# A change to a kernel

A Trainium2 kernel in raw Bass. Each change is traced through the code before it is run; then its result is given, and at the end why.

## The inputs

From the reference program:

~~~python
D_MODEL = 1024
BATCH = 1
SEQ = 512
DEPTH = 1
SSM_WIDTH = 512
SSM_GROUP = 16
SSM_GROUPS = SSM_WIDTH // SSM_GROUP
SSM_STATE = 64
DT_MIN = 0.001
DT_MAX = 0.1
N_HEADS = 8
N_KV_HEADS = 2
HEAD_DIM = 64
Q_PER_KV = N_HEADS // N_KV_HEADS
ATTN_WIDTH = N_HEADS * HEAD_DIM
KV_WIDTH = N_KV_HEADS * HEAD_DIM
WINDOW = 128
BLOCK = 128
SPLITS = (SSM_WIDTH,
          SSM_WIDTH + ATTN_WIDTH,
          SSM_WIDTH + ATTN_WIDTH + KV_WIDTH,
          SSM_WIDTH + ATTN_WIDTH + 2 * KV_WIDTH,
          SSM_WIDTH + ATTN_WIDTH + 2 * KV_WIDTH + D_MODEL)
IN_COLS = SSM_WIDTH + ATTN_WIDTH + 2 * KV_WIDTH + 2 * D_MODEL
N_GROUPS = 4
EXPERTS_PER_GROUP = 4
N_EXPERTS = N_GROUPS * EXPERTS_PER_GROUP
TOP_K = 2
D_EXPERT = 256
EPS = 1e-6
NEG = -1e30
kernel_name = "hybrid_s5_swa_sink_hmoe"
~~~

The reference program's inputs, by name, type and shape:

~~~text
x: float32 [1, 512, 1024]
norm_mix: float32 [1, 1024]
w_in: float32 [1, 1024, 3328]
ssm_lam_re: float32 [1, 32, 64]
ssm_lam_im: float32 [1, 32, 64]
ssm_log_dt: float32 [1, 32]
ssm_b_re: float32 [1, 32, 64, 16]
ssm_b_im: float32 [1, 32, 64, 16]
ssm_c_re: float32 [1, 32, 16, 64]
ssm_c_im: float32 [1, 32, 16, 64]
ssm_d: float32 [1, 512]
w_ssm_glu_val: float32 [1, 512, 1024]
w_ssm_glu_gate: float32 [1, 512, 1024]
q_norm: float32 [1, 64]
k_norm: float32 [1, 64]
attn_sinks: float32 [1, 8]
w_attn_up: float32 [1, 512, 1024]
w_out: float32 [1, 1024, 1024]
norm_ffn: float32 [1, 1024]
w_coarse: float32 [1, 1024, 4]
w_fine: float32 [1, 1024, 16]
w_expert_up: float32 [1, 16, 1024, 512]
w_expert_down: float32 [1, 16, 256, 1024]
~~~

## The kernel

This version passes the check below. Parts that the changes do not touch are left out, as marked.

~~~python
import math
from contextlib import ExitStack
import concourse.bass as bass
from concourse import mybir
F32 = mybir.dt.float32
F32R = mybir.dt.float32r
I32 = mybir.dt.int32
U32 = mybir.dt.uint32
ALU = mybir.AluOpType
ACT = mybir.ActivationFunctionType
AX_X = mybir.AxisListType.X
P = 128
# ... lines 13 to 19 left out
def hybrid_layer(nc, x, norm_mix, w_in, lam_re, lam_im, log_dt, b_re, b_im, c_re, c_im, d_skip,
                 w_glu_val, w_glu_gate, q_norm, k_norm, sinks, w_attn_up, w_out, norm_ffn,
                 w_coarse, w_fine, w_up, w_down, out):
    SEQ, D = x.shape[1], x.shape[2]
    DC = D // P
    TT = SEQ // P
# ... lines 26 to 29 left out
    ST = GROUPS * STATE // P
    SPC = ST // CT_
    SUB = 4
    CH = SEQ // SUB
    TCH = 2 * GCH
    HEADS, HD = sinks.shape[1], q_norm.shape[1]
    KVH = 2
    QPK = HEADS // KVH
    AW = HEADS * HD
    KW = KVH * HD
    NG = w_coarse.shape[2]
    NE = w_fine.shape[2]
    EPG = NE // NG
    DE = w_down.shape[2]
    UP_N = 2 * DE
    CAP = P
    MORE = SEQ // CAP - 1
    EARLY = 2
    NQ = 2 * KVH * QPK // 2
    assert CH == P and TCH * SUB == P and SPC * TCH == P and HD * 2 == P and UP_N == 512
    h2_rows = nc.dram_tensor("h2_rows", [SEQ, D], F32, kind="Internal").ap()
    y_rows = nc.dram_tensor("y_rows", [NE * CAP, D], F32, kind="Internal").ap()
    y_all = nc.dram_tensor("y_all", [NE * SEQ, D], F32, kind="Internal").ap()
    with ExitStack() as ctx:
        def sb(name, shape, dt=F32):
            return ctx.enter_context(nc.sbuf_tensor(name, shape, dt))
        def sem(name):
            return ctx.enter_context(nc.semaphore(name))
        SLOT = DC * 512
        DOWN = 2 * D
# ... lines 60 to 66 stand in the diff
        arenas = [sb("arena_front", [P, n_front]), sb("arena_back", [P, sum(sizes.values()) - n_front])]
        at, off = {}, 0
        for name, n in sizes.items():
            at[name] = off
            off += n
        def part(name, start, size, /, **dims):
            o = at[name] + start
            v = arenas[0][:, o:o + size] if name in front else arenas[1][:, o - n_front:o - n_front + size]
            if dims:
                v = v.rearrange("row (%s) -> row %s" % (" ".join(dims), " ".join(dims)),
                                **{k: d for k, d in list(dims.items())[1:]})
            return v
        def rounded(name, where, start, shape):
            return nc.alloc_sbuf_tensor_at(name, shape, F32R, offset=arena_at + 4 * (at[where] + start))
        raw = [part("raw", s * PIECE, PIECE) for s in range(2)]
        places = [("pair", 0), ("pair", 2 * PIECE), ("ht", 0), ("ht", 2 * PIECE)]
        w_high = [rounded(f"w_high{s}", name, o, [P, PIECE]) for s, (name, o) in enumerate(places)]
        w_low = [rounded(f"w_low{s}", name, o + PIECE, [P, PIECE]) for s, (name, o) in enumerate(places)]
        h_high = rounded("h_high", "ht", 0, [P, DC, SEQ])
# ... lines 86 to 92 stand in the diff
        ffn_gain = part("kt", 0, D)
        x2 = part("uz", 0, SLOT, t=TT, d=D)
        ts_gate = part("gs", 0, SLOT, m=DC, t=SEQ)
        ta_gate = part("ga", 0, SLOT, m=DC, t=SEQ)
        uT = part("uz", 0, CT_ * 512, c=CT_, j=SUB, n=CH)
        zT = part("uz", 0, CT_ * 512, c=CT_, t=SEQ)
        qT = part("qy", 0, 4 * 512, h=4, t=SEQ)
        u4 = part("u4", 0, ST * CH, s=ST, n=CH)
        qk_raw = [part("att", 256 * i, 256, h=4, d=HD) for i in range(2)]
        qk_sq = [part("att", 512 + 256 * i, 256, h=4, d=HD) for i in range(2)]
        qk_nrm = [part("att", 1024 + 256 * i, 256, h=4, d=HD) for i in range(4)]
        v_tok = part("v", 0, TT * KW, t=TT, n=KW)
        kT = part("kt", 0, KVH * SEQ, g=KVH, t=SEQ)
        probs = [part("att", 1024 * i, 1024, h=QPK, k=2 * P) for i in range(2)]
        pT = part("att", 2048, 1024, f=2, h=QPK, q=P)
        def R(i):
            return part("att", i * P, P)[0:ST, :]
        o = 0
        ssm = {}
        for name, n in [("Bre", 512), ("Bim", 512), ("Cre", 512), ("Cim", 512), ("CL", 2 * SPC * (SUB + 1) * TCH), ("toep", 512), ("Ec", 512), ("Es", 512),
                        ("w1T", 1024), ("w1", 1024)] + [(f"t{i}", 512) for i in range(4)] + [("Sre", 512), ("Sim", 512)]:
            ssm[name] = (o, n)
            o += n
        def spart(name, start=0, size=None, /, **dims):
            return part("ssm", ssm[name][0] + start, size or ssm[name][1], **dims)
# ... lines 118 to 122 left out
        Ec, Es = spart("Ec", q=SPC, n=CH), spart("Es", q=SPC, n=CH)
        w1T = spart("w1T", f=2, q=SPC, n=P)
        w1 = spart("w1", f=2, q=SPC, i=SUB, c=TCH)
        tb = [spart(f"t{i}", q=SPC, n=CH) for i in range(4)]
# ... lines 127 to 138 stand in the diff
        ones = sb("ones", [P, P])
        slot_no = sb("slot_no", [P, CAP])
        neg_dist = sb("neg_dist", [P, 2 * P])
# ... lines 142 to 159 left out
        c_exp = part("ga", 0, 1024, f=2, c=CT_, g=2, p=STATE)
# ... lines 161 to 167 left out
        rt = part("att", 0, 12 * TT * NE, f=12, t=TT, e=NE)
        lg = part("att", 768, TT * (NG + NE), t=TT, n=NG + NE)
        rs_ = sb("rs_", [P, 16, TT])
        tg = rounded("tg", "att", 1024, [P, NE, TT, 4])
# ... lines 172 to 176 left out
        gate_all = sb("gate_all", [P, NE])
# ... lines 178 to 182 left out
        pj = [bank("pj0"), bank("pj1")]
        tp = [bank("tp0"), bank("tp1")]
        sc = [bank("sc0"), bank("sc1")]
        mb = [bank("m0"), bank("m1")]
# ... lines 187 to 191 left out
        ring_loaded = [sem(f"ring_loaded{s}") for s in range(4)]
        raw_loaded = [sem("raw_loaded0"), sem("raw_loaded1")]
        high_done, low_done_v, low_done_p = sem("high_done"), sem("low_done_v"), sem("low_done_p")
# ... lines 195 to 201 stand in the diff
        xn_done = sem("xn_done")
        hT_done = sem("hT_done")
        pj_full, tp_full = sem("pj_full"), sem("tp_full")
# ... lines 205 to 225 left out
        route_done, flag_done = sem("route_done"), sem("flag_done")
        dve_chain, act_chain, pool_chain = sem("dve_chain"), sem("act_chain"), sem("pool_chain")
        pick_done, idx_full, idx_done = (sem(n) for n in ("pick_done", "idx_full", "idx_done"))
# ... lines 229 to 234 stand in the diff
        rows_back = [sem(f"rows_back{t}") for t in range(TT)]
        idx_taken = sem("idx_taken")
        gather_turn = sem("gather_turn")
# ... lines 238 to 248 left out
        for i in range(2 * DC + 1):
# ... lines 250 to 255 left out
            if i % 2 == 1:
                tp_order += [("pt", i // 2, f) for f in range(2 if i // 2 >= KVH else 1)]
# ... lines 258 to 264 left out
        G0 = KV0 + 2 * KW
        pieces = [("in", 0), ("in", 256), ("in", KV0), ("in", SSM_W), ("in", SSM_W + 256)] + \
                 [("in", G0 + 256 * i) for i in range(DC)] + [("merge", P * m) for m in range(DC)] + \
                 [("out", 256 * i) for i in range(D // 256)]
        NP = len(pieces)
        P_U, P_QKV, P_G, P_M, P_OUT = 0, 2, 5, 5 + DC, 5 + 2 * DC
        NOUT = NP - P_OUT
        on_pool = [n for n in range(NP) if n == 0 or P_G <= n < P_M]
        on_dve = [n for n in range(NP) if n not in on_pool]
# ... lines 274 to 279 stand in the diff
            if n < P_QKV:
                eng.wait_ge(pj_full, pj_order.index(("u", 2 * n + 1)) + 1)
            elif n < P_G:
# ... lines 283 to 285 left out
            elif n < P_OUT:
                eng.wait_ge(mg_full, 3 * (n - P_M + 1))
            else:
                eng.wait_ge(pj_full, n_pj + NOUT * (TT - 1) + n - P_OUT + 1)
# ... lines 290 to 296 left out
        def split_high(n):
            nc.scalar.wait_ge(raw_loaded[n % 2], piece_loads(n))
            if n >= P_OUT + 2:
                piece_used(nc.scalar, P_OUT - 1)
# ... lines 301 to 303 left out
            nc.scalar.activation(w_high[split_place(n)][:, 0:z], raw[n % 2][:, 0:z], ACT.Copy).then_inc(high_done, 1)
        def split_low(eng, n):
            eng.wait_ge(high_done, n + 1)
            z = piece_size(n)
# ... lines 308 to 313 stand in the diff
            return [w[split_place(n)][:, 0:z].rearrange(pat, **dims) for w in (w_high, w_low)]
        def merge_banks(m):
            return [pj[0], sc[0], mb[0]] if m % 2 == 0 else [pj[1], sc[1], mb[1]]
        def merge_tmp(m):
            return part("att", (m % 2) * 1536, 1536, f=3, t=SEQ)
# ... lines 319 to 323 left out
        def _(sp):
            for t in range(TT):
                sp.dma_start(x_in[:, t, :], x[0, t * P:(t + 1) * P, :]).then_inc(x_loaded[t], 16)
            def load_piece(n):
                kind, c0 = pieces[n]
                if n >= 2:
                    low_ready(sp, n - 2)
                done = raw_loaded[n % 2]
                if kind == "merge":
                    v = raw[n % 2][:, 0:1536].rearrange("p (f k n) -> p f k n", f=3, k=4)
                    for f, w in enumerate((w_glu_gate, w_glu_val, w_attn_up)):
                        sp.dma_start(v[:, f], w[0, :, c0:c0 + P].rearrange("(k p) n -> p k n", p=P)).then_inc(done, 16)
                else:
                    w = w_in if kind == "in" else w_out
                    sp.dma_start(raw[n % 2].rearrange("p (k n) -> p k n", k=DC),
# ... lines 339 to 341 left out
            for f, m in enumerate((b_re, b_im)):
                v = m[0].rearrange("(s g) p h -> g p s h", g=2)
                for gl in range(2):
                    sp.dma_start(b_raw[gl * STATE:(gl + 1) * STATE, f], v[gl]).then_inc(small_loaded, 16)
            for f, m in enumerate((c_re, c_im)):
                sp.dma_start(c_raw[:, f], m[0].rearrange("(c g) h p -> (g h) c p", c=CT_)).then_inc(small_loaded, 16)
            sp.dma_start(d_col[:], d_skip[0].rearrange("(k p) -> p k", p=P)).then_inc(small_loaded, 16)
            for h in range(2):
                sp.dma_start(qg[h * HD:(h + 1) * HD, 0:1], q_norm[0].rearrange("(p o) -> p o", o=1)).then_inc(small_loaded, 16)
                sp.dma_start(qg[h * HD:(h + 1) * HD, 1:2], k_norm[0].rearrange("(p o) -> p o", o=1)).then_inc(small_loaded, 16)
            sp.dma_start(sink[:], sinks[0:1, :].broadcast_to([P, HEADS])).then_inc(small_loaded, 16)
            sp.dma_start(rw[:, :, 0:NG], w_coarse[0].rearrange("(k p) n -> p k n", p=P)).then_inc(small_loaded, 16)
            sp.dma_start(rw[:, :, NG:NG + NE], w_fine[0].rearrange("(k p) n -> p k n", p=P)).then_inc(small_loaded, 16)
            load_piece(2)
            load_piece(3)
            sp.wait_ge(uT_done, CT_)
            for j in range(SUB):
                for q in range(SPC):
                    sp.dma_start(u4[j * TCH:(j + 1) * TCH, q::SPC, :],
                                 uT[q * TCH:(q + 1) * TCH, :, j, :]).then_inc(u4_loaded, 16)
            for n in range(4, NP):
                if n == P_OUT:
                    sp.wait_ge(zy_low, 2)
# ... lines 365 to 371 stand in the diff
                sp.dma_start(ring[e].rearrange("p (k n) -> p k n", k=DC),
                             w_up[0, e].rearrange("(k p) n -> p k n", p=P)).then_inc(ring_loaded[e], 16)
            with sp.Fori(0, NE // 4 - 1) as i:
                for r in range(4):
                    sp.wait_ge(up_full, i * 4 + (r + 1))
                    sp.dma_start(ring[r].rearrange("p (k n) -> p k n", k=DC),
# ... lines 378 to 385 stand in the diff
                with sp.Fori(0, MORE) as j:
                    with sp.Fori(0, NE) as e:
                        sp.wait_ge(o_dn, j * NE + e + 1)
                        sp.dma_start(ring[0].rearrange("p (k n) -> p k n", k=DC),
                                     w_up[0, bass.ds(e, 1)].rearrange("e (k p) n -> p (e k) n", p=P)).then_inc(o_w, 16)
                        sp.dma_start(down[0], w_down[0, bass.ds(e, 1)].rearrange("e (k p) n -> p (e k) n", p=P)).then_inc(o_w, 16)
            for t in range(TT):
                sp.wait_ge(sum_done, t + 1)
                sp.dma_start(out[0, t * P:(t + 1) * P, :], x2[:, t, :]).then_inc(out_stored, 16)
            sp.wait_ge(out_stored, 16 * TT)
            for b in range(2):
                sp.wait_ge(y_stored[b], 8 * NE)
            for t in range(TT):
                sp.wait_ge(h2_stored[t], 16)
        @block.gpsimd
        def _(g):
# ... lines 402 to 436 left out
            def rotations(c):
# ... lines 438 to 445 left out
                while m < CH // 2:
# ... lines 447 to 451 left out
                    g.tensor_tensor(Ec[:, :, 2 * m:2 * m + 1], tq[:, 0], tq[:, 1], ALU.subtract)
# ... lines 453 to 462 left out
                    g.tensor_tensor(Ec[:, :, m + 1:2 * m], tq[:, 0], tq[:, 1], ALU.subtract)
# ... lines 464 to 479 left out
            def gather(e2, e, n_free):
                if n_free is not None:
                    g.wait_ge(xt_full, n_free)
                g.tensor_copy(idx[:, e2:e2 + 1], idx_all[:, bass.ds(e, 1)]).then_inc(idx_taken, 1)
                g.wait_ge(idx_taken, e + 1)
# ... lines 485 to 497 stand in the diff
                        g.indirect_dma_start(gath[2 * t + k], None, rows,
                                             bass.IndirectOffsetOnAxis(dest[:, k, t:t + 1], 0)).then_inc(rows_back[t], 16)
            g.wait_ge(flag_done, 1)
            over = g.value_load(flag[0:1, 0:1], min_val=0, max_val=1)
            with g.If(over > 0):
                with g.Fori(0, MORE * NE) as b:
                    g.wait_ge(o_idx, b + 1)
                    g.sem_inc(gather_turn, 1)
                    g.indirect_dma_start(xg[0], None, h2_rows,
                                         bass.IndirectOffsetOnAxis(idx[:, 0:1], 0)).then_inc(o_gath, 16)
                g.wait_ge(o_st, 16 * MORE * NE)
                for b in range(2):
                    g.wait_ge(y_stored[b], 8 * NE)
                g.dma_start(y_all[0:NE * CAP, :], y_rows).then_inc(o_copy, 16)
                g.wait_ge(o_copy, 16)
                rows_of_tokens(y_all)
            with g.If(over < 1):
                for b in range(2):
                    g.wait_ge(y_stored[b], 8 * NE)
                g.wait_ge(dn_full, NE)
                rows_of_tokens(y_rows)
        @block.scalar
        def _(act):
# ... lines 521 to 523 left out
            act.dma_start(mix_gain, norm_mix[0:1, :].broadcast_to([P, D])).then_inc(mix_gain_loaded, 16)
# ... lines 525 to 528 left out
            act.activation(R(6), R(2), ACT.Exp, scale=float(SUB)).then_inc(prm_act, 1)
# ... lines 530 to 535 left out
            act.activation(R(8), R(9), ACT.Sin, scale=-1.0, bias=halfpi[0:ST, :]).then_inc(prm_act, 1)
            for n in range(2 * TT):
# ... lines 538 to 540 left out
                act.activation(h_high[:, 4 * f:4 * f + 4, t * P:(t + 1) * P], tp[b][:].rearrange("p (k n) -> p k n", k=4),
                               ACT.Copy).then_inc(h_high_done, 1)
                if n in (TT - 1, 2 * TT - 1):
                    split_high(n // TT)
            for c in range(CT_):
                n, b, _ = uses(pj_order, ("u", c))
                act.wait_ge(pj_full, n + 1)
                act.activation(uT[:, c].rearrange("p j n -> p n j"), pj[b][:].rearrange("p (n j) -> p n j", j=SUB),
                               ACT.Copy).then_inc(pj_free[b], 1)
# ... lines 550 to 553 left out
            for j in range(3 * TT):
# ... lines 555 to 559 left out
                act.activation(qk_sq[j % 2][:, 0:W // HD, :], pj[b][:, 0:W], ACT.Square).then_inc(qk_evac, 1)
                if j < TT:
                    act.activation(v_tok[:, j, :], pj[b][:, KW:2 * KW], ACT.Copy).then_inc(v_done, 1)
                act.activation(qk_raw[j % 2][:, 0:W // HD, :], pj[b][:, 0:W], ACT.Copy).then_inc(pj_free[b], 1)
                if j % TT == 0:
                    split_high(P_QKV + 1 + j // TT)
            for i in range(2 * DC + 1):
                if i < 2 * DC:
# ... lines 568 to 570 left out
                    act.activation(dst, pj[b][:], ACT.Tanh, scale=0.5).then_inc(pj_free[b], 1)
# ... lines 572 to 575 left out
                if i % 4 == 0 and i < 2 * DC:
# ... lines 577 to 579 left out
                    for f in range(2):
                        n, b, _ = uses(tp_order, ("w", c, f))
                        act.wait_ge(tp_full, n + 1)
                        act.activation(w1T[:, f], tp[b][:], ACT.Copy).then_inc(tp_free[b], 1)
# ... lines 584 to 598 left out
                if i % 2 == 0 and i >= 2:
# ... lines 600 to 603 left out
                    act.activation(qT[:, 2 * kv:2 * kv + 2, blk * P:(blk + 1) * P],
                                   pj[b][:, 0:2 * P].rearrange("p (h q) -> p h q", h=2), ACT.Copy).then_inc(pj_free[b], 1)
# ... lines 606 to 616 left out
                if i % 2 == 1:
# ... lines 618 to 620 left out
                    for f in range(2 if a >= KVH else 1):
                        n, b, _ = uses(tp_order, ("pt", a, f))
                        act.wait_ge(tp_full, n + 1)
                        act.activation(pT[:, f], tp[b][:], ACT.Copy).then_inc(tp_free[b], 1)
                        act.wait_ge(tp_free[b], uses(tp_order, ("pt", a, f))[2] + 1)
                        act.sem_inc(pT_done, 1)
                if i % 4 == 3:
                    c = i // 4
                    act.wait_ge(y_full, c + 1)
                    act.activation(tb[0], mb[0][:], ACT.Copy).then_inc(y_evac, 1)
                if i % 4 == 0 and i >= 4:
# ... lines 632 to 635 left out
                    act.activation(tb[2], tb[2], ACT.Tanh, scale=GELU_IN).then_inc(z_th, 1)
            act.wait_ge(av_done, NQ)
            piece_used(act, P_M - 1)
            act.activation(h_high[:, 4:8, :], qT, ACT.Copy).then_inc(zy_high, 1)
            act.wait_ge(z_done, CT_)
            act.activation(h_high[:, 0:4, :], zT, ACT.Copy).then_inc(zy_high, 1)
            def merged_high(m):
                act.wait_ge(merged_done, m + 1)
                act.activation(m_high[:, m, :], merge_tmp(m)[:, 1, :], ACT.Copy).then_inc(m_high_done, 1)
            for m in range(DC):
# ... lines 646 to 649 left out
                act.activation(merge_tmp(m)[:, 0, :], merge_banks(m)[0][:], ACT.Tanh, scale=0.25).then_inc(mg_act, 1)
# ... lines 651 to 653 left out
            for n in range(P_OUT + 1, NP):
                split_high(n)
            for t in range(TT):
                act.wait_ge(x2_done, NOUT * (t + 1))
                act.activation(part("att", t % 2 * D, D), x2[:, t, :], ACT.Square, accum_out=ssq[:, TT + t:TT + t + 1]).then_inc(sq_done, 1)
                if t:
                    act.wait_ge(n2_done, t)
# ... lines 661 to 697 stand in the diff
                for b in range(2):
                    act.wait_ge(y_stored[b], 8 * NE)
                with act.Fori(0, MORE) as j:
                    with act.Fori(0, NE) as e:
# ... lines 702 to 708 stand in the diff
                                           scale=gate[:, 0:1]).then_inc(o_y, 1)
                        act.wait_ge(o_y, (j * NE + e + 1) * 2)
                        act.dma_start(y_all[bass.ds((j + 1) * (NE * CAP) + e * CAP, CAP), :], y_out[0]).then_inc(o_st, 16)
                        act.wait_ge(o_st, (j * NE + e + 1) * 16)
        @block.vector
        def _(v):
# ... lines 715 to 727 left out
            def norm2(t):
                v.wait_ge(sq_done, TT + t + 1)
                mean_var(ssq[:, TT + t:TT + t + 1], D)
# ... lines 731 to 811 left out
            v.tensor_copy(prm[:], tp[b][:, 0:7 * ST].rearrange("p (f s) -> p f s", f=7)).then_inc(tp_free[b], 1)
# ... lines 813 to 857 left out
            for f, dst in enumerate((Cre, Cim)):
                n, b, used = uses(tp_order, ("ct", f))
                v.wait_ge(tp_full, n + 1)
                v.tensor_copy(dst, tp[b][:].rearrange("p (s c) -> p s c", c=TCH)).then_inc(tp_free[b], 1)
# ... lines 862 to 927 left out
            def softmax(a):
# ... lines 929 to 932 left out
                if a >= 2:
                    v.wait_ge(tp_full, uses(tp_order, ("pt", a - 2, 1 if (a - 2) >= KVH else 0))[0] + 1)
# ... lines 935 to 947 left out
                tt(st(2), snk, st(0), ALU.subtract).then_inc(m_ready, 1)
# ... lines 949 to 990 left out
            def gelu(c):
# ... lines 992 to 994 left out
                stt(f1, uc, d_col[:, c:c + 1], mb[1][:], ALU.mult, ALU.add).then_inc(yv_done, 1)
# ... lines 996 to 1032 left out
            tt(h_low[:, 4:8, :], qT, h_high[:, 4:8, :].bitcast(F32), ALU.subtract).then_inc(zy_low, 1)
            v.wait_ge(zy_high, 2)
            v.wait_ge(z_done, CT_)
            tt(h_low[:, 0:4, :], zT, h_high[:, 0:4, :].bitcast(F32), ALU.subtract).then_inc(zy_low, 1)
# ... lines 1037 to 1059 left out
            for t in range(TT):
                for p_ in range(NOUT):
                    n = NOUT * t + p_
                    v.wait_ge(pj_full, n_pj + n + 1)
                    xs = x2[:, t, p_ * 256:(p_ + 1) * 256]
                    stt(xs, pj[n % 2][:, 0:256], 0.5, xs, ALU.mult, ALU.add).then_inc(x2_done, 1)
# ... lines 1066 to 1086 left out
            tt(r(0, NG), coarse, bc(col(0), [P, TT, NG]), ALU.subtract).then_inc(r_dve, 1)
# ... lines 1088 to 1103 left out
            tt(s_(6), s_(2), s_(1), ALU.subtract).then_inc(r_dve, 1)
# ... lines 1105 to 1119 left out
            mark(tt(tg[:, :, :, 2], ev(r(8)), tg[:, :, :, 1].bitcast(F32), ALU.subtract))
            settle()
            v.wait_ge(lg_full, TT + 1)
            link(v.tensor_copy(r(10), sc[0][:, 0:TT * NE].rearrange("p (t e) -> p t e", t=TT)))
            link(ts(r(7), r(6), -float(4 * SEQ), float(4 * SEQ), ALU.mult, ALU.add))
            tt(pos[:].rearrange("p e t -> p t e"), r(10), r(7), ALU.add).then_inc(route_done, 1)
            v.wait_ge(route_done, 1)
            for e in range(NE):
                if e >= 2:
                    v.wait_ge(idx_full, e - 1)
                tt(pick[e % 2], bc(slot_no[:].rearrange("p (o n) -> p o n", o=1), [P, TT, CAP]),
                   bc(pos[:, e, :].rearrange("p (t o) -> p t o", o=1), [P, TT, CAP]), ALU.is_equal).then_inc(pick_done, 1)
                if e in (EARLY + 1, NE - 1):
                    k = 0 if e < NE - 1 else 1
                    lo, hi = (0, EARLY) if k == 0 else (EARLY, NE)
                    v.wait_ge(idx_full, hi)
# ... lines 1136 to 1153 stand in the diff
                link(tt(r(9), r(oh), r(10), ALU.mult))
                link(v.tensor_reduce(s_(12), r(9), AX_X, ALU.add))
                link(stt(s_(11), s_(11), float(CAP), s_(12), ALU.mult, ALU.add))
                for j in range(1, MORE + 1):
                    link(ts(s_(13), s_(12), float(j * CAP), float((NE - 1) * CAP), ALU.is_ge, ALU.mult))
                    link(tt(s_(11), s_(11), s_(13), ALU.add))
                link(v.tensor_copy(dest[:, k, :], s_(11)))
# ... lines 1161 to 1173 stand in the diff
                    v.wait_ge(y_stored[b], 8 * NE)
                with v.Fori(0, MORE) as j:
                    ts(pos[:], pos[:], float(-CAP), None, ALU.add).then_inc(o_pos, 1)
                    v.wait_ge(o_pos, j + 1)
                    v.sem_inc(gather_turn, 1)
                    with v.Fori(0, NE) as e:
                        tt(pick[0], bc(slot_no[:].rearrange("p (o n) -> p o n", o=1), [P, TT, CAP]),
                           bc(pos[:, bass.ds(e, 1), :].rearrange("p e (t o) -> p (e t) o", o=1), [P, TT, CAP]),
                           ALU.is_equal).then_inc(o_pick, 1)
                        v.wait_ge(o_idxf, j * NE + e + 1)
                        v.tensor_copy(idx[:, 0:1], sc[0][:, 128:129])
                        v.tensor_reduce(gate[:, 0:1], sc[0][:, 129:131], AX_X, ALU.add).then_inc(o_idx, 1)
                        v.wait_ge(o_xt, j * NE + e + 1)
                        for f in range(2):
                            v.tensor_copy(xgT[0][:, 4 * f:4 * f + 4, :], tp[f][:].rearrange("p (k n) -> p k n", k=4)
                                          ).then_inc(o_xtd, 1)
                        v.wait_ge(o_th, j * NE + e + 1)
                        stt(a1_e[0], th_e[0], 1.0, pj[0][:, 0:DE], ALU.add, ALU.mult).then_inc(o_act, 1)
                        v.wait_ge(o_act, (j * NE + e) * 2 + 1)
                        stt(act_e[0], a1_e[0], 0.5, pj[0][:, DE:UP_N], ALU.mult, ALU.mult).then_inc(o_act, 1)
# ... lines 1194 to 1203 left out
        def _(pe):
# ... lines 1205 to 1217 left out
            def product(dst, terms):
                for i, ((sh, sl), (mh, ml)) in enumerate(terms):
                    pe.matmul(dst, sh, mh, start=i == 0, stop=False)
                    pe.matmul(dst, sh, ml, start=False, stop=False)
                    ins = pe.matmul(dst, sl, mh, start=False, stop=i == len(terms) - 1)
                return ins
# ... lines 1224 to 1226 left out
            both = lambda hl, *ix: tuple(x[(slice(None),) + ix] for x in hl)
# ... lines 1228 to 1258 left out
            for j in range(3 * TT):
# ... lines 1260 to 1264 left out
                product(pj[b][:, 0:256], [(both(h_hl, k, tok), both(w, k, slice(None))) for k in range(DC)]).then_inc(pj_full, 1)
# ... lines 1266 to 1405 left out
            for t in range(TT):
                for p_ in range(NOUT):
                    if t == 0:
                        piece_ready(P_OUT + p_)
                    w = piece_w(P_OUT + p_, k=DC, n=256)
# ... lines 1411 to 1413 left out
                    product(pj[n % 2][:, 0:256], [(both(m_hl, k, slice(t * P, (t + 1) * P)), both(w, k, slice(None))) for k in range(DC)]
# ... lines 1415 to 1424 left out
            pe.matmul(sc[0][:, 0:TT * NE], before[:], flat(6), start=True, stop=False)
            pe.matmul(sc[0][:, 0:TT * NE], ones[:], flat(7), start=False, stop=True).then_inc(lg_full, 1)
            pe.matmul(mb[0][:, 0:NE], ones[:], cnt[:], start=True, stop=True).then_inc(lg_full, 1)
            pe.wait_ge(route_done, 1)
            for e in range(NE):
# ... lines 1430 to 1432 left out
                for t in range(TT):
                    ins = pe.matmul(sc[k][:, c0:c0 + 4], pick[e % 2][:, t, :], tg[:, e, t, :], start=t == 0, stop=t == TT - 1)
                ins.then_inc(idx_full, 1)
            def turn_rows(e4, e, n_rows):
                pe.wait_ge(gathered[e4 % 2], n_rows)
                for f in range(2):
                    if not (isinstance(e, int) and e == 0):
                        pe.wait_ge(xt_done, e * 2 + (f - 1))
# ... lines 1441 to 1454 stand in the diff
                pe.wait_ge(act_done, (e + 1) * 2)
                if not (isinstance(e, int) and e == 0):
                    pe.wait_ge(at_done, e)
# ... lines 1458 to 1474 stand in the diff
                    n4 = (e4 + 1) % 4
# ... lines 1476 to 1482 stand in the diff
                step(e, e, 0, first=e == 0)
            with pe.Fori(0, NE // 4 - 2) as i:
                for r in range(4):
                    step(r, i * 4 + (r + 4), i + 1)
# ... lines 1487 to 1493 stand in the diff
            over = pe.value_load(flag[0:1, 0:1], min_val=0, max_val=1)
            with pe.If(over > 0):
                w = ring[0].rearrange("p (k n) -> p k n", k=DC)
                with pe.Fori(0, MORE) as j:
                    with pe.Fori(0, NE) as e:
                        b = j * NE + e
                        pe.wait_ge(o_pick, b + 1)
                        for t in range(TT):
                            ins = pe.matmul(sc[0][:, 128:132], pick[0][:, t, :],
                                            tg[:, bass.ds(e, 1), t, :].rearrange("p e n -> p (e n)"), start=t == 0, stop=t == TT - 1)
                        ins.then_inc(o_idxf, 1)
                        pe.wait_ge(o_gath, (b + 1) * 16)
                        for k in range(DC):
                            ins = pe.transpose(tp[k // 4][:, (k % 4) * P:(k % 4 + 1) * P], xg[0][:, k * P:(k + 1) * P], ident[:])
# ... lines 1508 to 1510 left out
                        for k in range(DC):
                            ins = pe.matmul(pj[0][:], xgT[0][:, k, :], w[:, k, :], start=k == 0, stop=k == DC - 1)
                        ins.then_inc(o_up, 1)
                        pe.wait_ge(o_act, (b + 1) * 2)
                        for k in range(2):
                            ins = pe.transpose(sc[1][:, k * P:(k + 1) * P], act_e[0][:, k * P:(k + 1) * P], ident[:])
                        ins.then_inc(o_at, 1)
# ... lines 1518 to 1524 stand in the diff
        'w_out', 'norm_ffn', 'w_coarse', 'w_fine', 'w_expert_up', 'w_expert_down']
_OUTS = [((1, 512, 1024), 'float32')]
def kernel(**inputs):
# ... lines 1528 to 1544 left out
~~~

## The check

Each version is built for the chip and then run in the instruction-level simulator with its race detector on. The run must end, and the outputs must be finite and agree with the reference within bounds. A version can fail by a data race, a semaphore race, a deadlock, NaN or inf, wrong values, a read of memory that it has not written, or a refusal by the build. The simulator fills memory that was never written with NaN and refuses most reads of bytes that still belong to an earlier tile. The race detector takes semaphore waits and drains, with what follows from them, as order. Queue order serves between TensorE's matmuls and transposes, except in the row-tile case below; on another engine it does not order a compute instruction's write after an earlier compute instruction's read, whatever the distance. It also counts as data races, when nothing orders them, two engines on one PSUM bank and 32-partition quadrant, reads included; two matmuls from different row tiles of one tiling mode into one bank and quadrant; and two Pool instructions in which different Q7 cores both read or both write the same 16 partitions, the cores being counted from each operand's start partition. A wait on an engine's compute instruction covers its earlier compute instructions. Most reads of SBUF or PSUM bytes last written under another tensor's name are refused, padding included.

## Change 1, to the kernel above

~~~diff
--- before.py
+++ after.py
@@ -60,7 +60,7 @@
         SSM_FLOATS = 2 * 512 + 2 * 512 + 2 * SPC * (SUB + 1) * TCH + 512 + 2 * 512 + 2 * 512 + 2 * 512 + 6 * 512
         PIECE = DC * 256
         sizes = dict(raw=2 * PIECE, pair=4 * PIECE, ht=2 * SLOT, uz=CT_ * 512, qy=4 * 512, gs=SLOT, ga=SLOT, u4=ST * CH,
-                     att=3 * 1024, v=TT * KW, kt=KVH * SEQ, ssm=max(SSM_FLOATS, 4 * DOWN))
+                     att=3 * 1024, v=TT * KW, kt=KVH * SEQ, ssm=max(SSM_FLOATS, 4 * DOWN + 6 * 256))
         arena_at = (nc.sbuf_base + 31) // 32 * 32
         front = ("raw", "pair", "ht")
         n_front = sum(sizes[name] for name in front)
@@ -86,7 +86,10 @@
         h_low = rounded("h_low", "ht", SLOT, [P, DC, SEQ])
         m_high = rounded("m_high", "gs", 0, [P, DC, SEQ])
         m_low = rounded("m_low", "ga", 0, [P, DC, SEQ])
-        down = [part("ssm", s * DOWN, DOWN, k=2, n=D) for s in range(4)]
+        down = [part("ssm", s * DOWN, DOWN, k=2, n=D) for s in range(2)]
+        up_high = [rounded(f"up_high{s}", "gs", s * SLOT, [P, SLOT]) for s in range(2)]
+        down_high = [rounded(f"down_high{s}", "ssm", (2 + s) * DOWN, [P, DOWN]) for s in range(2)]
+        down_low = [rounded(f"down_low{s}", "ssm", s * DOWN, [P, DOWN]) for s in range(2)]
         x_in = part("gs", 0, SLOT, t=TT, d=D)
         xn = part("ga", 0, SLOT, t=TT, d=D)
         mix_gain = part("qy", 0, D)
@@ -127,12 +130,16 @@
         Sre, Sim = spart("Sre", q=SPC, n=CH), spart("Sim", q=SPC, n=CH)
         xg = [part("raw", D * i, D) for i in range(2)]
         xgT = [part("raw", 2 * D + D * i, D, k=DC, n=P) for i in range(2)]
-        y_out = [part("gs", D * i, D) for i in range(2)]
-        th_e = [part("gs", 2048 + 256 * i, 256) for i in range(2)]
-        a1_e = [part("gs", 2560 + 256 * i, 256) for i in range(2)]
-        act_e = [part("gs", 3072 + 256 * i, 256) for i in range(2)]
-        actT = [part("gs", 3584 + 256 * i, 256, k=2, n=P) for i in range(2)]
-        pick = [rounded(f"pick{i}", "u4", 512 * i, [P, TT, CAP])[:] for i in range(2)]
+        xt_high = [rounded("xt_high0", "raw", 2 * D, [P, DC, P]), rounded("xt_high1", "u4", 0, [P, DC, P])]
+        xt_low = [rounded("xt_low0", "raw", 3 * D, [P, DC, P]), rounded("xt_low1", "u4", D, [P, DC, P])]
+        y_out = [part("att", 1280 + D * i, D) for i in range(2)]
+        at_high = [rounded(f"at_high{i}", "att", 1280 + 2 * D + 512 * i, [P, 2, P]) for i in range(2)]
+        at_low = [rounded(f"at_low{i}", "att", 1280 + 2 * D + 512 * i + 256, [P, 2, P]) for i in range(2)]
+        actT = part("att", 1280 + 2 * D, 256, k=2, n=P)
+        th_e = [part("ssm", 4 * DOWN + 256 * i, 256) for i in range(2)]
+        a1_e = [part("ssm", 4 * DOWN + 512 + 256 * i, 256) for i in range(2)]
+        act_e = [part("ssm", 4 * DOWN + 1024 + 256 * i, 256) for i in range(2)]
+        pick = [rounded(f"pick{i}", "att", 1280 + 512 * i, [P, TT, CAP])[:] for i in range(2)]
         gath = [part("pair", D * i, D) for i in range(2 * TT)]
         ident = sb("ident", [P, P])
         before = sb("before", [P, P])
@@ -195,7 +202,7 @@
         h_high_done = sem("h_high_done")
         zy_high, zy_low = sem("zy_high"), sem("zy_low")
         m_high_done, m_low_done = sem("m_high_done"), sem("m_low_done")
-        down_loaded = [sem(f"down_loaded{s}") for s in range(4)]
+        down_loaded = [sem(f"down_loaded{s}") for s in range(2)]
         sq_done = sem("sq_done")
         var_done = sem("var_done")
         rstd_done = sem("rstd_done")
@@ -229,6 +236,9 @@
         gathered = [sem("gathered0"), sem("gathered1")]
         y_stored = [sem("y_stored0"), sem("y_stored1")]
         xt_full, xt_done, up_full, th_done, act_done = (sem(n) for n in ("xt_full", "xt_done", "up_full", "th_done", "act_done"))
+        up_high_done, first_low_done, up_low_done = sem("up_high_done"), sem("first_low_done"), sem("up_low_done")
+        down_high_done, down_low_done = sem("down_high_done"), sem("down_low_done")
+        xt_high_done, at_high_done = sem("xt_high_done"), sem("at_high_done")
         at_full, at_done, dn_full, y_scaled = (sem(n) for n in ("at_full", "at_done", "dn_full", "y_scaled"))
         o_pick, o_idxf, o_idx, o_gath, o_xt, o_xtd, o_up = (sem(n) for n in ("o_pick", "o_idxf", "o_idx", "o_gath", "o_xt", "o_xtd", "o_up"))
         o_th, o_act, o_at, o_atd, o_dn, o_y, o_st, o_w, o_pos, o_copy = (sem(n) for n in ("o_th", "o_act", "o_at", "o_atd", "o_dn", "o_y", "o_st", "o_w", "o_pos", "o_copy"))
@@ -274,6 +284,7 @@
         def split_place(n):
             return n % 2 if n < P_OUT + 2 else 2 + n % 2
         ring = [part(name, o, SLOT) for name, o in (places[split_place(P_OUT + e)] for e in range(4))]
+        up_low = [rounded(f"up_low{e}", *places[split_place(P_OUT + e)], [P, SLOT]) for e in range(4)]
         def piece_size(n):
             return 3 * 512 if pieces[n][0] == "merge" else PIECE
         def piece_used(eng, n):
@@ -308,6 +319,8 @@
             s = split_place(n)
             eng.tensor_tensor(w_low[s][:, 0:z], raw[n % 2][:, 0:z], w_high[s][:, 0:z].bitcast(F32), ALU.subtract
                               ).then_inc(low_done_p if n in on_pool else low_done_v, 1)
+        def half(h):
+            return slice(h * SLOT // 2, (h + 1) * SLOT // 2)
         def piece_w(n, /, **dims):
             z = piece_size(n)
             pat = "p (%s) -> p %s" % (" ".join(dims), " ".join(dims))
@@ -365,7 +378,7 @@
                     sp.dma_start(ffn_gain, norm_ffn[0:1, :].broadcast_to([P, D])).then_inc(ffn_gain_loaded, 16)
                     sp.dma_start(x2[:, :, :], x[0].rearrange("(t p) d -> p t d", p=P)).then_inc(x_again, 16)
                 load_piece(n)
-            for e in range(4):
+            for e in range(2):
                 sp.dma_start(down[e], w_down[0, e].rearrange("(k p) n -> p k n", p=P)).then_inc(down_loaded[e], 16)
             for e in range(4):
                 piece_used(sp, P_OUT + e)
@@ -378,8 +391,11 @@
                                  w_up[0, bass.ds(i * 4 + (r + 4), 1)].rearrange("e (k p) n -> p (e k) n", p=P)
                                  ).then_inc(ring_loaded[r], 16)
                     sp.wait_ge(dn_full, i * 4 + (r + 1))
-                    sp.dma_start(down[r], w_down[0, bass.ds(i * 4 + (r + 4), 1)].rearrange("e (k p) n -> p (e k) n", p=P)
-                                 ).then_inc(down_loaded[r], 16)
+                    sp.dma_start(down[r % 2], w_down[0, bass.ds(i * 4 + (r + 2), 1)].rearrange("e (k p) n -> p (e k) n", p=P)
+                                 ).then_inc(down_loaded[r % 2], 16)
+            for e in range(NE - 4, NE - 2):
+                sp.wait_ge(dn_full, e + 1)
+                sp.dma_start(down[e % 2], w_down[0, e + 2].rearrange("(k p) n -> p k n", p=P)).then_inc(down_loaded[e % 2], 16)
             sp.wait_ge(flag_done, 1)
             over = sp.value_load(flag[0:1, 0:1], min_val=0, max_val=1)
             with sp.If(over > 0):
@@ -485,13 +501,27 @@
                 g.sem_inc(gather_turn, 1)
                 g.indirect_dma_start(xg[e2], None, h2_rows,
                                      bass.IndirectOffsetOnAxis(idx[:, e2:e2 + 1], 0)).then_inc(gathered[e2], 16)
+            for h in range(2):
+                g.wait_ge(up_high_done, h + 1)
+                g.tensor_tensor(up_low[0][:, half(h)], ring[0][:, half(h)], up_high[0][:, half(h)].bitcast(F32), ALU.subtract
+                                ).then_inc(first_low_done, 1)
+            def low_down(e2, e):
+                g.wait_ge(down_high_done, e + 1)
+                g.tensor_tensor(down_low[e2][:], down[e2].rearrange("p k n -> p (k n)"), down_high[e2][:].bitcast(F32), ALU.subtract
+                                ).then_inc(down_low_done, 1)
             g.wait_ge(idx_done, 1)
             gather(0, 0, None)
             gather(1, 1, None)
             g.wait_ge(idx_done, 2)
-            with g.Fori(0, NE // 2 - 1) as i:
+            gather(0, 2, 2)
+            gather(1, 3, 4)
+            low_down(0, 0)
+            with g.Fori(0, NE // 2 - 2) as i:
                 for r in range(2):
-                    gather(r, i * 2 + (r + 2), i * 4 + 2 * (r + 1))
+                    gather(r, i * 2 + (r + 4), i * 4 + 2 * (r + 3))
+                    low_down(1 - r, i * 2 + (r + 1))
+            for e in range(NE - 3, NE):
+                low_down(e % 2, e)
             def rows_of_tokens(rows):
                 for t in range(TT):
                     for k in range(2):
@@ -661,37 +691,68 @@
                     act.dma_start(h2_rows[(t - 1) * P:t * P, :], xg[(t - 1) % 2]).then_inc(h2_stored[t - 1], 16)
             act.wait_ge(n2_done, TT)
             act.dma_start(h2_rows[(TT - 1) * P:, :], xg[(TT - 1) % 2]).then_inc(h2_stored[TT - 1], 16)
+            def high_up(e4, e, rnd, h):
+                if h == 0:
+                    act.wait_ge(ring_loaded[e4], rnd * 16 + 16)
+                    if not (isinstance(e, int) and e < 2):
+                        act.wait_ge(up_full, e - 1)
+                act.activation(up_high[e4 % 2][:, half(h)], ring[e4][:, half(h)], ACT.Copy).then_inc(up_high_done, 1)
+            def high_down(e4, e, rnd):
+                act.wait_ge(down_loaded[e4 % 2], rnd * 32 + (e4 // 2 * 16 + 16))
+                if not (isinstance(e, int) and e < 2):
+                    act.wait_ge(dn_full, e - 1)
+                act.activation(down_high[e4 % 2][:], down[e4 % 2].rearrange("p k n -> p (k n)"), ACT.Copy).then_inc(down_high_done, 1)
+            def high_rows(e4, e):
+                for f in range(2):
+                    act.wait_ge(xt_full, e * 2 + (f + 1))
+                    act.activation(xt_high[e4 % 2][:, 4 * f:4 * f + 4, :], tp[f][:].rearrange("p (k n) -> p k n", k=4),
+                                   ACT.Copy).then_inc(xt_high_done, 1)
+            def high_act(e4, e):
+                act.wait_ge(at_full, e + 1)
+                act.activation(at_high[e4 % 2][:], sc[1][:, 0:2 * P].rearrange("p (k n) -> p k n", k=2), ACT.Copy).then_inc(at_high_done, 1)
+            def rows_out(e4, e, n_store):
+                b = e4 % 2
+                if n_store is not None:
+                    act.wait_ge(y_stored[b], n_store)
+                act.wait_ge(dn_full, e + 1)
+                for h in range(2):
+                    act.activation(y_out[b][:, h * 512:(h + 1) * 512], mb[h][:], ACT.Copy,
+                                   scale=gate_all[:, bass.ds(e, 1)]).then_inc(y_scaled, 1)
+                act.wait_ge(y_scaled, (e + 1) * 2)
+                act.dma_start(y_rows[bass.ds(e * CAP, CAP), :], y_out[b]).then_inc(y_stored[b], 16)
+            def step(r, e, rnd, before=True, two_before=True, last=False):
+                n4, nrnd = (r + 1) % 4, (rnd if r < 3 else rnd + 1)
+                if not last:
+                    high_up(n4, e + 1, nrnd, 0)
+                if two_before:
+                    n_store = None if isinstance(e, int) and e < 4 else rnd * 32 + (r // 2 * 16 - 32)
+                    rows_out((r + 2) % 4, e - 2, n_store)
+                if not last:
+                    high_up(n4, e + 1, nrnd, 1)
+                act.wait_ge(up_full, e + 1)
+                act.activation(th_e[r % 2], pj[r % 2][:, 0:DE], ACT.Tanh, scale=0.5).then_inc(th_done, 1)
+                if before:
+                    high_act((r + 3) % 4, e - 1)
+                if not last:
+                    high_rows(n4, e + 1)
+                high_down(r, e, rnd)
+            high_up(0, 0, 0, 0)
+            high_up(0, 0, 0, 1)
             act.wait_ge(r_dve, 1)
             act.activation(rt[:, 0, :, 0:NG], rt[:, 0, :, 0:NG], ACT.Exp).then_inc(r_act, 1)
             act.wait_ge(r_dve, 2)
             act.activation(rs_[:, 6, :], rs_[:, 6, :], ACT.Exp).then_inc(r_act, 1)
-            def up_part(e4, n):
-                act.wait_ge(up_full, n)
-                b = e4 % 2
-                act.activation(th_e[b], pj[b][:, 0:DE], ACT.Tanh, scale=0.5).then_inc(th_done, 1)
-            def down_part(e4, e, n_at, n_dn, n_store):
-                b = e4 % 2
-                act.wait_ge(at_full, n_at)
-                act.activation(actT[b], sc[1][:, 0:2 * P], ACT.Copy).then_inc(at_done, 1)
-                if n_store is not None:
-                    act.wait_ge(y_stored[b], n_store)
-                act.wait_ge(dn_full, n_dn)
-                for h in range(2):
-                    act.activation(y_out[b][:, h * 512:(h + 1) * 512], mb[h][:], ACT.Copy,
-                                   scale=gate_all[:, bass.ds(e, 1)]).then_inc(y_scaled, 1)
-                act.wait_ge(y_scaled, n_dn * 2)
-                act.dma_start(y_rows[bass.ds(e * CAP, CAP), :], y_out[b]).then_inc(y_stored[b], 16)
-            up_part(0, 1)
-            for e in range(1, 3):
-                up_part(e, e + 1)
-                down_part(e - 1, e - 1, e, e, None)
-            up_part(3, 4)
-            down_part(2, 2, 3, 3, 16)
-            with act.Fori(0, NE // 4 - 1) as i:
+            high_rows(0, 0)
+            for e in range(4):
+                step(e, e, 0, before=e >= 1, two_before=e >= 2)
+            with act.Fori(0, NE // 4 - 2) as i:
                 for r in range(4):
-                    up_part(r, i * 4 + (r + 5))
-                    down_part((r + 3) % 4, i * 4 + (r + 3), i * 4 + (r + 4), i * 4 + (r + 4), (i * 2 + (r + 3) // 2) * 16)
-            down_part(3, NE - 1, NE, NE, 16 * ((NE - 1) // 2))
+                    step(r, i * 4 + (r + 4), i + 1)
+            for e in range(NE - 4, NE):
+                step(e % 4, e, e // 4, last=e == NE - 1)
+            rows_out(2, NE - 2, 8 * NE - 16)
+            high_act(3, NE - 1)
+            rows_out(3, NE - 1, 8 * NE - 16)
             act.wait_ge(flag_done, 1)
             over = act.value_load(flag[0:1, 0:1], min_val=0, max_val=1)
             with act.If(over > 0):
@@ -702,7 +763,7 @@
                         act.wait_ge(o_up, j * NE + e + 1)
                         act.activation(th_e[0], pj[0][:, 0:DE], ACT.Tanh, scale=0.5).then_inc(o_th, 1)
                         act.wait_ge(o_at, j * NE + e + 1)
-                        act.activation(actT[0], sc[1][:, 0:2 * P], ACT.Copy).then_inc(o_atd, 1)
+                        act.activation(actT, sc[1][:, 0:2 * P].rearrange("p (k n) -> p k n", k=2), ACT.Copy).then_inc(o_atd, 1)
                         act.wait_ge(o_dn, j * NE + e + 2)
                         for h in range(2):
                             act.activation(y_out[0][:, h * 512:(h + 1) * 512], mb[h][:], ACT.Copy,
@@ -1136,18 +1197,37 @@
                     got = sc[k][:, 128:128 + 4 * (hi - lo)].rearrange("p (e n) -> p e n", n=4)
                     v.tensor_copy(idx_all[:, lo:hi], got[:, :, 0])
                     v.tensor_reduce(gate_all[:, lo:hi], got[:, :, 1:3], AX_X, ALU.add).then_inc(idx_done, 1)
-            def rows_turned(e4, n):
+            def low_rows(e4, e):
                 for f in range(2):
-                    v.wait_ge(xt_full, n * 2 + (f - 1))
-                    v.tensor_copy(xgT[e4 % 2][:, 4 * f:4 * f + 4, :], tp[f][:].rearrange("p (k n) -> p k n", k=4)
-                                  ).then_inc(xt_done, 1)
-            def swiglu(e4, n):
+                    v.wait_ge(xt_high_done, e * 2 + (f + 1))
+                    fs = (slice(None), slice(4 * f, 4 * f + 4), slice(None))
+                    tt(xt_low[e4 % 2][fs], tp[f][:].rearrange("p (k n) -> p k n", k=4), xt_high[e4 % 2][fs].bitcast(F32),
+                       ALU.subtract).then_inc(xt_done, 1)
+            def low_up(e4, e, h):
+                v.wait_ge(up_high_done, e * 2 + (h + 1))
+                tt(up_low[e4][:, half(h)], ring[e4][:, half(h)], up_high[e4 % 2][:, half(h)].bitcast(F32), ALU.subtract
+                   ).then_inc(up_low_done, 1)
+            def low_act(e4, e):
+                v.wait_ge(at_high_done, e + 1)
+                tt(at_low[e4 % 2][:], sc[1][:, 0:2 * P].rearrange("p (k n) -> p k n", k=2), at_high[e4 % 2][:].bitcast(F32),
+                   ALU.subtract).then_inc(at_done, 1)
+            def swiglu(e4, e):
                 b = e4 % 2
-                v.wait_ge(th_done, n)
+                v.wait_ge(th_done, e + 1)
                 stt(a1_e[b], th_e[b], 1.0, pj[b][:, 0:DE], ALU.add, ALU.mult).then_inc(act_done, 1)
-                v.wait_ge(act_done, n * 2 - 1)
+                v.wait_ge(act_done, e * 2 + 1)
                 stt(act_e[b], a1_e[b], 0.5, pj[b][:, DE:UP_N], ALU.mult, ALU.mult).then_inc(act_done, 1)
-            rows_turned(0, 1)
+            def step(r, e, before=True, last=False):
+                n4 = (r + 1) % 4
+                if not last:
+                    low_up(n4, e + 1, 0)
+                swiglu(r, e)
+                if before:
+                    low_act((r + 3) % 4, e - 1)
+                if not last:
+                    low_rows(n4, e + 1)
+                    low_up(n4, e + 1, 1)
+            low_rows(0, 0)
             for k, oh in enumerate((3, 5)):
                 link(tt(r(8), r(oh), bc(e_no[:].rearrange("p (o n) -> p o n", o=1), [P, TT, NE]), ALU.mult))
                 link(v.tensor_reduce(s_(11), r(8), AX_X, ALU.add))
@@ -1161,13 +1241,14 @@
             v.wait_ge(lg_full, TT + 2)
             link(v.tensor_reduce(flag_f[:], mb[0][:, 0:NE], AX_X, ALU.max))
             v.tensor_scalar(flag[0:1, 0:1], flag_f[0:1, 0:1], float(CAP), None, ALU.is_gt).then_inc(flag_done, 1)
-            with v.Fori(0, NE // 2 - 1) as i:
-                for r_ in range(2):
-                    swiglu(r_, i * 2 + (r_ + 1))
-                    rows_turned(1 - r_, i * 2 + (r_ + 2))
-            swiglu(0, NE - 1)
-            rows_turned(1, NE)
-            swiglu(1, NE)
+            for e in range(4):
+                step(e, e, before=e >= 1)
+            with v.Fori(0, NE // 4 - 2) as i:
+                for r_ in range(4):
+                    step(r_, i * 4 + (r_ + 4))
+            for e in range(NE - 4, NE):
+                step(e % 4, e, last=e == NE - 1)
+            low_act(3, NE - 1)
             over = v.value_load(flag[0:1, 0:1], min_val=0, max_val=1)
             with v.If(over > 0):
                 for b in range(2):
@@ -1441,14 +1522,21 @@
                     for k in range(4):
                         ins = pe.transpose(tp[f][:, k * P:(k + 1) * P], xg[e4 % 2][:, (4 * f + k) * P:(4 * f + k + 1) * P], ident[:])
                     ins.then_inc(xt_full, 1)
-            def up(e4, e, n_loaded):
-                pe.wait_ge(ring_loaded[e4], n_loaded)
+            def up(e4, e):
                 pe.wait_ge(xt_done, (e + 1) * 2)
                 if not (isinstance(e, int) and e < 2):
                     pe.wait_ge(act_done, e * 2 - 2)
-                w = ring[e4].rearrange("p (k n) -> p k n", k=DC)
-                for k in range(DC):
-                    ins = pe.matmul(pj[e4 % 2][:], xgT[e4 % 2][:, k, :], w[:, k, :], start=k == 0, stop=k == DC - 1)
+                w = [x[:].rearrange("p (k n) -> p k n", k=DC) for x in (up_high[e4 % 2], up_low[e4])]
+                for h in range(2):
+                    if isinstance(e, int) and e == 0:
+                        pe.wait_ge(first_low_done, h + 1)
+                    else:
+                        pe.wait_ge(up_low_done, e * 2 + (h - 1))
+                    for k in range(h * DC // 2, (h + 1) * DC // 2):
+                        xs, ws = both((xt_high[e4 % 2], xt_low[e4 % 2]), k), both(w, k)
+                        pe.matmul(pj[e4 % 2][:], xs[0], ws[0], start=k == 0, stop=False)
+                        pe.matmul(pj[e4 % 2][:], xs[0], ws[1], start=False, stop=False)
+                        ins = pe.matmul(pj[e4 % 2][:], xs[1], ws[0], start=False, stop=k == DC - 1)
                 ins.then_inc(up_full, 1)
             def turn_act(n4, e):
                 e4 = (n4 + 3) % 4
@@ -1458,17 +1546,18 @@
                 for k in range(2):
                     ins = pe.transpose(sc[1][:, k * P:(k + 1) * P], act_e[e4 % 2][:, k * P:(k + 1) * P], ident[:])
                 ins.then_inc(at_full, 1)
-            def down_(e4, e, n_loaded):
+            def down_(e4, e):
                 pe.wait_ge(at_done, e + 1)
-                pe.wait_ge(down_loaded[e4], n_loaded)
+                pe.wait_ge(down_low_done, e + 1)
                 if not (isinstance(e, int) and e == 0):
                     pe.wait_ge(y_scaled, e * 2)
+                w = [x[:].rearrange("p (k n) -> p k n", k=2) for x in (down_high[e4 % 2], down_low[e4 % 2])]
                 for h in range(2):
-                    for k in range(2):
-                        ins = pe.matmul(mb[h][:], actT[e4 % 2][:, k, :], down[e4][:, k, h * 512:(h + 1) * 512], start=k == 0, stop=k == 1)
+                    ins = product(mb[h][:], [(both((at_high[e4 % 2], at_low[e4 % 2]), k), both(w, k, slice(h * 512, (h + 1) * 512)))
+                                             for k in range(2)])
                 ins.then_inc(dn_full, 1)
             def step(e4, e, rnd, first=False, last=False):
-                up(e4, e, rnd * 16 + 16)
+                up(e4, e)
                 if not first:
                     turn_act(e4, e - 1)
                 if not last:
@@ -1476,7 +1565,7 @@
                     turn_rows(n4, e + 1, (rnd if e4 < 3 else rnd + 1) * 32 + (16 * (n4 // 2) + 16))
                 if not first:
                     p4 = (e4 + 3) % 4
-                    down_(p4, e - 1, (rnd if e4 else rnd - 1) * 16 + 16)
+                    down_(p4, e - 1)
             pe.wait_ge(idx_done, 2)
             turn_rows(0, 0, 16)
             for e in range(4):
@@ -1487,7 +1576,7 @@
             for e in range(NE - 4, NE):
                 step(e % 4, e, e // 4, last=e == NE - 1)
             turn_act(0, NE - 1)
-            down_(3, NE - 1, 16 * (NE // 4))
+            down_(3, NE - 1)
             pe.wait_ge(dn_full, NE)
             pe.sem_inc(o_dn, 1)
             pe.wait_ge(flag_done, 1)
@@ -1518,7 +1607,7 @@
                         pe.wait_ge(o_atd, b + 1)
                         for h in range(2):
                             for k in range(2):
-                                ins = pe.matmul(mb[h][:], actT[0][:, k, :], down[0][:, k, h * 512:(h + 1) * 512], start=k == 0, stop=k == 1)
+                                ins = pe.matmul(mb[h][:], actT[:, k, :], down[0][:, k, h * 512:(h + 1) * 512], start=k == 0, stop=k == 1)
                         ins.then_inc(o_dn, 1)
 _INS = ['x', 'norm_mix', 'w_in', 'ssm_lam_re', 'ssm_lam_im', 'ssm_log_dt', 'ssm_b_re', 'ssm_b_im', 'ssm_c_re',
         'ssm_c_im', 'ssm_d', 'w_ssm_glu_val', 'w_ssm_glu_gate', 'q_norm', 'k_norm', 'attn_sinks', 'w_attn_up',
~~~

### Trace

1. The hunks, in order.
 - sizes: `ssm` becomes max(SSM_FLOATS, 4*DOWN + 6*256).
 - Views: two `down` slots instead of four; new `up_high` (gs, ga), `down_high` and `down_low` (ssm).
 - Expert views: `xt_high/xt_low` (raw, u4); `y_out`, `at_high/at_low`, `actT` and `pick` move to att from 1280; `th_e/a1_e/act_e` move to ssm.
 - Semaphores: two `down_loaded`; new `up_high_done`, `first_low_done`, `up_low_done`, `down_high_done`, `down_low_done`, `xt_high_done`, `at_high_done`.
 - `up_low` laid over `ring`; helper `half`.
 - SP: down loads through two slots.
 - Pool: first up remainder, `low_down`, gather loop re-indexed.
 - Act: new `step` with high parts and `rows_out`. The overflow block uses `actT`.
 - DVE: `low_rows`, `low_up`, `low_act`, `swiglu`, `step`.
 - PE: three-term products in `up` and `down_`; waits changed.

2. Space. SSM_FLOATS = 1024+1024+1280+512+1024+1024+1024+3072 = 9984. The new term is 8192+1536 = 9728, so the max does not grow. `th_e` to `act_e` end at 9728, inside ssm.

3. Do the att views leave att? att is 3072 floats, then v (512) and kt (1024). `y_out[1]` is 2304..3328, `at_high[0]` 3328..3584, `at_low[0]` 3584..3840, `at_high[1]` 3840..4096, `at_low[1]` 4096..4352. kt ends at 4608, so all stay before ssm. kt also holds `ffn_gain`, but Act has passed `act.wait_ge(n2_done, TT)` before any `at_high`, and DVE's `low_act` waits on `at_high_done`. That orders them. `tg` is 1024..1280, untouched; `pick` is 1280..2304, last read in the main path before `idx_done` 2.

4. up split. Act increments `up_high_done` twice per expert. `low_up` waits `e * 2 + (h + 1)`: expert 1 needs 3 and 4. `up_low_done` counts from expert 1, and PE waits `e * 2 + (h - 1)`: 1 and 2 for expert 1, 29 and 30 for expert 15. Expert 0 uses `first_low_done` 1 and 2 from Pool. Reuse of `up_high[e%2]` waits `up_full` e-1, which is `up(e-2)`. The gs/ga bytes held `m_high` and `m_low`; Act has waited all `x2_done`, hence all `pj_full`. `ring_loaded` rounds: at i=1, r=3, expert 12 uses nrnd 3, i.e. 64, its fourth load. Closed.

5. down split. SP loads experts 0 and 1, then `i * 4 + (r + 2)` = 2..13, then 14 and 15. `high_down` waits `rnd * 32 + (e4 // 2 * 16 + 16)`: expert 0 needs 16, 2 needs 32, 4 needs 48. Pool does `low_down` 0, then 1..12 in six trips, then 13..15. Each reload follows `dn_full` of the slot's former expert. Counts close.

6. Can Pool, PE and Act block each other? `low_down(1)` follows gather(4), which waits `xt_full` 6, i.e. `turn_rows(2)` in PE step 1; `down_(1)` is in PE step 2. Gathers end at 5*2+1+4 = 15. In PE step e+1, `down_(e)` needs `y_scaled` 2e from `rows_out(e-1)`, early in Act step e+1 and needing only `dn_full` e. `down_(e)` also needs `at_done` from DVE step e+1, after `swiglu(e+1)`, whose tanh follows `up(e+1)`, already issued in PE step e+1. No cycle.

7. PSUM. `tp[f]` and `sc[1]` are read by Act, then by DVE after `xt_high_done` or `at_high_done`, then rewritten by PE after `xt_done` or `at_done`. `pj` goes Act, DVE, PE through `th_done` and `act_done`. `mb` is protected by `y_scaled`. The Trainium skill makes any two engines on one bank and quadrant a collision; these waits separate them. Accumulation starts only at k == 0 and runs through both halves.

8. SBUF reuse. `xt_high[e%2]` waits `xt_full` of e, which follows `up(e-1)` and so `up(e-2)` on PE. `at_high[e%2]` waits `at_full` of e, after `down_(e-2)`. `th_e`, `a1_e` and `act_e` are ordered through `act_done`, then `up_full`. Closed.

9. `y_out` reuse. `rows_out(x)` writes `y_out[x%2]`, then stores it by DMA with `.then_inc(y_stored[b], 16)`. Before it rewrites the buffer, stores 0..x-2 of that parity must be over, which needs 16*(x//2). The removed code agrees: `down_part(2, 2, 3, 3, 16)` waited 16 for expert 2. The new step passes x = e-2 with `n_store = None if isinstance(e, int) and e < 4 else rnd * 32 + (r // 2 * 16 - 32)`.
 - e=2 and e=3: None, first uses of both slots, correct.
 - e=4 (i=0, r=0, rnd=1): 32+0-32 = 0, while `rows_out(2)` needs 16 for expert 0's store.
 - e=5: 0, needs 16 on slot 1.
 - e=6: 16, needs 32. e=11 (rnd 2, r 3): 64+16-32 = 48, needs 64.
 - e=12 (rnd 3): 96-32 = 64, needs 80.
 - Final `rows_out(2, NE - 2, 8 * NE - 16)`: 112 = 16*7, correct.
 The wait in `step` is one store short throughout.

10. Does something else order expert 0's store before expert 2's write? The store reads `y_out[0]` after `y_scaled` 2. Nothing between then and Act step 4 waits on `y_stored[0]`: `dn_full`, `up_full` and `y_scaled` come from PE and Act, and SP and Pool wait `y_stored` only at the end. Issue on Act's queue does not complete a DMA; the Trainium skill's DMA page makes the completion semaphore at its full count the ordering. So the ACTIVATE into `y_out[0]` at step 4 is an unordered write over bytes the DMA may still be reading. This holds on every schedule.

11. A consequence: stores 0 and 2 may be in flight together on `y_stored[0]`, so the wait for 16 at e=6 can be met by a mix of their increments. The skill warns of exactly that sharing. It is met after the write in step 10.

12. Overflow path. `pick[0]` (1280..1792) now overlaps `y_out[0]` (1280..2304). The printed lines of DVE's next trip rewrite `pick[0]` without waiting for `o_st`. Lines 1194 to 1203 are left out, and whether the inputs overflow is not shown, so this stays secondary.

13. Forecast: the split arithmetic, counts and banks close, but `n_store` is 16 too small. The first fault is Act overwriting `y_out[0]` for expert 2 with expert 0's store unordered, a data race; the semaphore ambiguity ranks behind it.

Verdict before the run: it fails with a data race (chance of passing: 4 in 100).

### Result

The version failed with a data race.

~~~text
RaceCondition: Single-core race (core 0)
WRITE(arena_back) without proper synchronization with prior op READ(arena_back) that updates y_stored0 to 16, but this WRITE only waited on y_stored0 >= 0. The prior op is SDMA packets on HWDGE queue of Activation (qActDynamicHW) engines 0,1,2,3,4,5,6,7,8,9,10,11,12,13,14,15 (#8 on engine 0).
Prior Instruction I-1572 : ACT DMACopy wait:S[y_scaled]>=2 out=[dt.float32@y_rows_set:[[1024, 128], [1, 1024]]] in=[dt.float32@arena_back_set+15616:[[28928, 128], [1, 1024]]] queue=qActDynamicHW mode=Copy oob_is_err=True cce_op=AluOpType.bypass single_packet=False ant_dge_precooked=True  update:S[y_stored0]+=16
Current Instruction I-1637 : ACT Activation out=[dt.float32@arena_back_set+15616:[[28928, 128], [1, 512]]] in=[dt.float32@m0_set:[[512, 128], [1, 512]], 0, dt.float32@gate_all_set:R[Activation_tmp_1635][[16, 128], [1, 1]], 0] func=ActivationFunctionType.Copy  update:S[y_scaled]++1
~~~

## Trying a fix

Step 9 found it: ACT I-1637 rewrites y_out[0] at offset 15616 after y_stored0 >= 0, while I-1572's store brings 16. The constant in n_store needs -16. Step 12's overlap, y_out[0] over pick[0] in the overflow block, is removed by using y_out[1] there.

~~~diff
--- before.py
+++ after.py
@@ -726,5 +726,5 @@
                     high_up(n4, e + 1, nrnd, 0)
                 if two_before:
-                    n_store = None if isinstance(e, int) and e < 4 else rnd * 32 + (r // 2 * 16 - 32)
+                    n_store = None if isinstance(e, int) and e < 4 else rnd * 32 + (r // 2 * 16 - 16)
                     rows_out((r + 2) % 4, e - 2, n_store)
                 if not last:
@@ -767,8 +767,8 @@
                         act.wait_ge(o_dn, j * NE + e + 2)
                         for h in range(2):
-                            act.activation(y_out[0][:, h * 512:(h + 1) * 512], mb[h][:], ACT.Copy,
+                            act.activation(y_out[1][:, h * 512:(h + 1) * 512], mb[h][:], ACT.Copy,
                                            scale=gate[:, 0:1]).then_inc(o_y, 1)
                         act.wait_ge(o_y, (j * NE + e + 1) * 2)
-                        act.dma_start(y_all[bass.ds((j + 1) * (NE * CAP) + e * CAP, CAP), :], y_out[0]).then_inc(o_st, 16)
+                        act.dma_start(y_all[bass.ds((j + 1) * (NE * CAP) + e * CAP, CAP), :], y_out[1]).then_inc(o_st, 16)
                         act.wait_ge(o_st, (j * NE + e + 1) * 16)
         @block.vector
~~~

The waits become 16 for steps 4 and 5, 32 for 6 and 7, up to 96 for 14 and 15, each counting only stores already issued, so no deadlock arises. In the overflow block y_out[1], 2304..3328, clears pick[0] and actT, and Act has waited for both y_stored counts. The remaining risk is a fault hidden behind the first, perhaps resting on left-out lines. Chance of passing: 85 in 100.

The patched version passed the check.

The run confirms that `- 16` closes the reported race; it was not run on a chip. The patch cures the fault. It gives up the overlap of a slot's store with the rewrite two experts later, which was never safe. Moving the overflow block to `y_out[1]` parts it from `pick[0]`, but no run tested that hunk alone, nor is it shown that the inputs reach the block.

## Why change 1 failed

Rewriting a `y_out` slot for expert x requires the x // 2 earlier stores from it to be complete, a count of 16 * (x // 2). The message shows this for x = 2, where the store brings 16 and the wait is for 0; the other counts follow from the code. The Trainium skill's DMA page gives the ground: only the full completion increment shows that the transfer is done. Before the change, `down_part` waited for the right counts.

A chip has the same hazard: nothing holds the ACTIVATE until the store has read the buffer. Whether the bytes would be overtaken in practice is not run.

The trace in hindsight. The forecast of a data race was right. Step 9 decided it, and step 10 ruled out any other order.

One step is false. Step 6 says `rows_out(e-1)` is "needing only `dn_full` e", but it also runs `act.wait_ge(y_stored[b], n_store)` when `n_store` is not None. Those stores are already issued, so no cycle follows.

Step 11's second fault, a wait for 16 at e = 6 while two stores share `y_stored[0]`, is gone from the patched version, which waits for 32 there and lets no two stores of a slot be in flight together.

Step 12 rests in part on left-out lines. Its overlap of `pick[0]` and `y_out[0]` no longer matters in the overflow block of the patched version, which uses `y_out[1]`; whether the check's inputs reach that path is not shown.

The pass supports the count, bank and deadlock steps under the simulator.

To carry over. When a software pipeline delays a buffer's store by a further step, recompute the reuse wait from the index of the item being written, and test it on the first looped trip. A wait for 0 protects nothing.
